# A change to a kernel

A Trainium2 kernel in Tile. Each change is traced through the code before it is run; then its result is given, and at the end why.

## The inputs

From the reference program:

~~~python
D_MODEL = 1024
BATCH = 1
SEQ = 256
DEPTH = 2
HEAD_DIM = 64
Q_BLOCK = 128
MIX_W = 256
N_BRANCH = 4
SB_HEADS = 4
NSA_HEADS = 4
NSA_GATES = 3
CMP_LEN = 32
CMP_STRIDE = 16
SEL_LEN = 64
SEL_TOPK = 16
WINDOW = 512
RET_HEADS = 4
RET_CHUNK = 128
GLA_HEADS = 4
GLA_DK = 32
GLA_DV = 64
GLA_LOWRANK = 16
GLA_TAU = 16.0
GLA_CHUNK = 64
PEER_HEADS = 8
N_KEYS = 128
N_EXPERTS = N_KEYS * N_KEYS
PEER_TOPK = 16
PEER_QDIM = 256
PEER_BLOCK = 128
DN_ALPHA = (2 * DEPTH) ** 0.25
DN_BETA = (8 * DEPTH) ** -0.25
LN_EPS = 1e-5
NEG = -1e30
IN_WIDTHS = (
    MIX_W, MIX_W, MIX_W,
    NSA_HEADS * HEAD_DIM,
    HEAD_DIM, HEAD_DIM, HEAD_DIM, HEAD_DIM, HEAD_DIM, HEAD_DIM,
    NSA_HEADS * NSA_GATES,
    MIX_W, MIX_W, MIX_W, MIX_W,
    GLA_HEADS * GLA_DK, GLA_HEADS * GLA_DK,
    GLA_HEADS * GLA_DV, GLA_HEADS * GLA_DV,
    GLA_LOWRANK,
    N_BRANCH * D_MODEL,
)
IN_TOTAL = sum(IN_WIDTHS)
kernel_name = 'hybrid_sb_nsa_ret_gla_peer_deepnorm'
def setup_inputs(seed: int = 0) -> dict:
    key = jax.random.key(seed)
    ks = jax.random.split(key, 24)
    f32 = jnp.float32
    L = DEPTH
    def nrm(k, shape, scale):
        return jax.random.normal(k, shape, f32) * scale
    return {
        'x': nrm(ks[0], (BATCH, SEQ, D_MODEL), 1.0),
        'ln_in_g': 1.0 + nrm(ks[1], (D_MODEL,), 0.02),
        'ln_in_b': nrm(ks[2], (D_MODEL,), 0.02),
        'w_in': nrm(ks[3], (L, D_MODEL, IN_TOTAL), D_MODEL ** -0.5),
        'nsa_cmp_pos': nrm(ks[4], (L, CMP_LEN, HEAD_DIM), 0.1),
        'nsa_cmp_wk': nrm(ks[5], (L, CMP_LEN * HEAD_DIM, HEAD_DIM), (CMP_LEN * HEAD_DIM) ** -0.5),
        'nsa_cmp_wv': nrm(ks[6], (L, CMP_LEN * HEAD_DIM, HEAD_DIM), (CMP_LEN * HEAD_DIM) ** -0.5),
        'ret_gn_g': 1.0 + nrm(ks[7], (L, MIX_W), 0.02),
        'ret_gn_b': nrm(ks[8], (L, MIX_W), 0.02),
        'gla_w_alpha': nrm(ks[9], (L, GLA_LOWRANK, GLA_HEADS * GLA_DK), GLA_LOWRANK ** -0.5),
        'gla_b_alpha': nrm(ks[10], (L, GLA_HEADS * GLA_DK), 0.1),
        'gla_norm_g': 1.0 + nrm(ks[11], (L, GLA_HEADS * GLA_DV), 0.02),
        'w_branch': nrm(ks[12], (L, N_BRANCH, MIX_W, D_MODEL), DN_BETA * MIX_W ** -0.5),
        'w_out': nrm(ks[13], (L, D_MODEL, D_MODEL), DN_BETA * D_MODEL ** -0.5),
        'ln1_g': 1.0 + nrm(ks[14], (L, D_MODEL), 0.02),
        'ln1_b': nrm(ks[15], (L, D_MODEL), 0.02),
        'peer_wq': nrm(ks[16], (L, D_MODEL, PEER_HEADS * PEER_QDIM), D_MODEL ** -0.5),
        'peer_keys': nrm(ks[17], (L, PEER_HEADS, 2, N_KEYS, PEER_QDIM // 2), (PEER_QDIM // 2) ** -0.5),
        'peer_u': nrm(ks[18], (L, N_EXPERTS, D_MODEL), D_MODEL ** -0.5),
        'peer_v': nrm(ks[19], (L, N_EXPERTS, D_MODEL), DN_BETA * PEER_HEADS ** -0.5),
        'ln2_g': 1.0 + nrm(ks[20], (L, D_MODEL), 0.02),
        'ln2_b': nrm(ks[21], (L, D_MODEL), 0.02),
    }
def setup_inputs(seed=0):
    import zlib
    import numpy as np
    out = dict(_drawn_inputs(seed))
    spreads = {}
    factors = {'nsa_cmp_pos': 5.289,
     'ret_gn_g': 25.381,
     'ret_gn_b': 25.373,
     'gla_w_alpha': 4.853,
     'gla_b_alpha': 8.0,
     'gla_norm_g': 24.595,
     'nsa_cmp_wk': 3.246}
    for name, (base, spread) in spreads.items():
        noise = np.random.default_rng([zlib.crc32(name.encode()), seed]).standard_normal(out[name].shape)
        drawn = base * np.exp(spread * noise) if base else spread * noise
        out[name] = jnp.asarray(drawn.astype(out[name].dtype))
    for name, factor in factors.items():
        out[name] = (out[name] * factor).astype(out[name].dtype)
    return out
~~~

## The kernel

This version passes the check below. Parts that the changes do not touch are left out, as marked.

~~~python
import math
from contextlib import ExitStack, nullcontext
import numpy as np
import concourse.bass as bass
import concourse.tile as tile
from concourse import mybir
from concourse._compat import with_exitstack
F32 = mybir.dt.float32
F32R = mybir.dt.float32r
F16 = mybir.dt.float16
I32 = mybir.dt.int32
U32 = mybir.dt.uint32
# ... lines 13 to 16 left out
P = 128
S = 256
D = 1024
ND = D // P
# ... lines 21 to 23 left out
NEG = -1e30
NB = 128
# ... lines 26 to 31 stand in the diff
    ("glat", 9 * 128), ("ones", 128),
    ("sbmask", 128), ("sbbias", 128), ("negtri", 128), ("negones", 128),
# ... lines 34 to 44 left out
def make_consts():
    c = np.zeros((P, CWID), np.float64)
    def put(name, a):
        o, w = COFF[name]
        c[: a.shape[0], o:o + w] = a.reshape(a.shape[0], w)
    i = np.arange(P)
    s_, t_ = i[:, None], i[None, :]
    strict = (s_ < t_).astype(np.float64)
    put("sbmask", strict)
    put("sbbias", np.where(strict > 0, 0.0, NEG))
    put("negtri", -(s_ >= t_).astype(np.float64))
    put("negones", -np.ones((P, P)))
    ret = np.zeros((P, 4, 256))
    for h in range(4):
        lg = math.log1p(-(2.0 ** (-5.0 - h)))
        dg = np.where(t_ >= s_, np.exp(lg * np.maximum(t_ - s_, 0)), 0.0) * 0.125
        ret[:, h, :128] = dg
        ret[:, h, 128:] = np.exp(lg * (t_ + 128 - s_)) * 0.125
    put("ret", ret)
    glat = np.zeros((P, 9, P))
    for j in range(7):
        m = 1 << j
        ref = (t_ // (2 * m)) * 2 * m + m - 1
        upper = (t_ // m) % 2 == 1
        glat[:, j] = np.where(upper, (s_ > ref) & (s_ <= t_), (s_ > t_) & (s_ <= ref)) / 16.0
    glat[:, 7] = (s_ > t_) / 16.0
    glat[:, 8] = (s_ <= t_) / 16.0
# ... lines 72 to 89 left out
    for j in range(7):
        m = 1 << j
        full = ((s_ // (2 * m)) == (t_ // (2 * m))) & ((s_ // m) % 2 == 0)
# ... lines 93 to 96 left out
def lay_out(x, ln_in_g, ln_in_b, w_in, nsa_cmp_pos, nsa_cmp_wk, nsa_cmp_wv, ret_gn_g, ret_gn_b,
            gla_w_alpha, gla_b_alpha, gla_norm_g, w_branch, w_out, ln1_g, ln1_b,
            peer_wq, peer_keys, peer_u, peer_v, ln2_g, ln2_b):
    A = lambda v: np.ascontiguousarray(np.asarray(v))
    w_in = A(w_in)
    L = w_in.shape[0]
# ... lines 103 to 108 left out
    assert len(cols) == N_T * P
    cols += r(3228, 4096)
    wt = w_in[:, :, cols].reshape(L, ND, P, N_T + 32, P).transpose(0, 3, 2, 1, 4)
    c1 = r(512, 256) + r(1932, 256)
    c2 = r(2700, 256) + r(1216, 64) + r(1344, 64) + r(1408, 12) + r(3212, 16)
    wn1 = w_in[:, :, c1].reshape(L, 4, 2, P, 512).transpose(0, 1, 3, 2, 4)
    wn2 = w_in[:, :, c2].reshape(L, 4, 2, P, 412).transpose(0, 1, 3, 2, 4)
    pos = A(nsa_cmp_pos).reshape(L, 16, 2, 64).transpose(0, 2, 3, 1).reshape(L, P, 16)
    wk = A(nsa_cmp_wk).reshape(L, 16, P, 64).transpose(0, 2, 1, 3)
    wv = A(nsa_cmp_wv).reshape(L, 16, P, 64).transpose(0, 2, 1, 3)
    chan = np.stack([A(ret_gn_g).reshape(L, 2, P), A(ret_gn_b).reshape(L, 2, P),
                     A(gla_norm_g).reshape(L, 2, P)], axis=1).transpose(0, 3, 1, 2)
    wq = A(peer_wq).reshape(L, ND, P, 16, P).transpose(0, 3, 2, 1, 4)[:, 4:]
    wq0 = A(peer_wq)[:, :, :512].reshape(L, 4, 2, P, 512).transpose(0, 1, 3, 2, 4)
    keys = A(peer_keys).transpose(0, 4, 1, 2, 3).reshape(L, P, 16, P)
    u = A(peer_u).reshape(L, NB, P, ND, P).transpose(0, 1, 4, 3, 2)
    v = A(peer_v).reshape(L, NB, P, D)
    consts, masks, small = make_consts()
    d = dict(
        x=A(x).reshape(S, D), ln_in_g=A(ln_in_g), ln_in_b=A(ln_in_b), wt=wt, wn1=wn1, wn2=wn2, pos=pos, wk=wk, wv=wv,
        chan=chan, walpha=A(gla_w_alpha), balpha=A(gla_b_alpha).reshape(L, 1, P),
        wbr=A(w_branch).reshape(L, 4, 2, P, D), wout=A(w_out).reshape(L, ND, P, D),
# ... lines 131 to 135 left out
def trunk(ctx: ExitStack, tc: tile.TileContext, a: dict, out: bass.AP):
    nc = tc.nc
    L = a["wt"].shape[0]
    mm = nc.tensor.matmul
# ... lines 140 to 143 left out
    root = ctx.enter_context(tc.tile_pool(name="root", bufs=1))
    stream = ctx.enter_context(tc.tile_pool(name="stream", bufs=3))
    psr = ctx.enter_context(tc.tile_pool(name="psr", bufs=2, space=PSUM))
    psa = ctx.enter_context(tc.tile_pool(name="psa", bufs=2, space=PSUM))
    psb = [None]
    nx = [None, None]
    def open_nx(l):
        nx[1] = ExitStack()
        nx[0] = nx[1].enter_context(tc.tile_pool(name=f"nx{l}", bufs=1, side="right", reuse_waits="tile"))
# ... lines 153 to 161 left out
    xh = root.tile([P, ND, S], F32R, name="xh")
    xl = root.tile([P, ND, S], F32R, name="xl")
    def bank(name):
        return psr.tile([P, 512], F32, tag="rot", name=name)
    def abank(name):
        return psa.tile([P, 512], F32, tag="att", name=name)
    def two(name):
        return psb[0].tile([P, 2, 512], F32, tag="two", name=name)
    def split(raw, hi, lo, pool=False):
        act(hi, raw, AF.Copy)
# ... lines 172 to 175 left out
    last_lo, last_mm, ln_end = [None], [None], [None]
    def unit(src, shape=(P, D), pool=False, where=None, raws=None):
        raw = (raws or stream).tile(list(shape), F32, tag="raw", name="raw")
        nc.sync.dma_start(raw, src)
        hi = (where or stream).tile(list(shape), F32R, tag="hi", name="hi")
        lo = (where or stream).tile(list(shape), F32R, tag="lo", name="lo")
        split(raw, hi, lo, pool)
        return hi, lo
    def ahead(src, w, pool=False, ks_=range(4)):
        return [unit(src[k2], (P, 2, w), pool and k2 > 1, nx[0] if k2 == 3 else None) for k2 in ks_]
    def rows(us, o, w, ks_=(0, 1, 2, 3), tbs=(0, 1)):
        for tb in tbs:
            sl = slice(tb * P, (tb + 1) * P)
            for k2, (hi, lo) in zip(ks_, us):
                for j in range(2):
                    k = 2 * k2 + j
                    mm(o[:, tb, :w], xh[:, k, sl], hi[:, j, :], start=k == 0, stop=False)
                    mm(o[:, tb, :w], xh[:, k, sl], lo[:, j, :], start=False, stop=False)
                    last_mm[0] = mm(o[:, tb, :w], xl[:, k, sl], hi[:, j, :], start=False, stop=k == ND - 1)
    def three(o, ah, al, bh, bl, start, stop):
        mm(o, ah, bh, start=start, stop=False)
        mm(o, ah, bl, start=False, stop=False)
        return mm(o, al, bh, start=False, stop=stop)
    def tblock(src, o, pool=False, fresh=False):
        hi, lo = unit(src, (P, ND, P), pool)
        if fresh:
            for n, (w, x_) in enumerate(((hi, xh), (lo, xh), (hi, xl))):
                for k in range(ND):
                    last_mm[0] = mm(o, w[:, k, :], x_[:, k, :], start=n == 0 and k == 0, stop=n == 2 and k == ND - 1)
            return
        for k in range(ND):
            last_mm[0] = three(o, hi[:, k, :], lo[:, k, :], xh[:, k, :], xl[:, k, :], k == 0, k == ND - 1)
    def rsqrt_eps(var, shape, tag):
        v = tiny.tile(shape, F32, tag=tag + "v", name=tag + "v")
        nc.gpsimd.tensor_scalar(v, var, EPS, None, op0=ALU.add)
        nc.gpsimd.tensor_tensor(v, v, mhalf[:, :shape[1]], op=ALU.pow)
        return v
    def layer_norm(get, src, g_src, b_src, pool, last=None):
        g = pool.tile([P, D], F32, tag="lng", name="lng", bufs=1)
        b = pool.tile([P, D], F32, tag="lnb", name="lnb", bufs=1)
        for t_, s_ in ((g, g_src), (b, b_src)):
            nc.sync.dma_start(t_, bass.AP(tensor=s_.tensor, offset=s_.offset, ap=[[0, P], [1, D]]))
        def block(tb):
            st = tiny.tile([P, 4, 6], F32, tag="lnst", name="lnst")
            with tc.issue_after(ln_end[0].ins) if tb else nullcontext():
# ... lines 221 to 227 left out
            for k in range(2):
                c = slice(k * 512, k * 512 + 512)
                xt = x_sb[:, tb, c]
                stt(xt, src[:, tb, c], mv[:, 0:1], g[:, c], op0=ALU.subtract, op1=ALU.mult)
                ln_end[0] = stt(xt, xt, rs, b[:, c], op0=ALU.mult, op1=ALU.add)
                if last is not None:
                    nc.sync.dma_start(last[tb * P:(tb + 1) * P, c], xt)
            def turn():
                with tc.issue_after(last_mm[0].ins) if last_mm[0] else nullcontext():
                    for k in range(2):
                        pt = abank("pt")
                        for i in range(4):
                            nc.tensor.transpose(pt[:, i * P:(i + 1) * P], x_sb[:, tb, (4 * k + i) * P:(4 * k + i + 1) * P], identr)
                        ptv = pt.rearrange("p (k t) -> p k t", k=4)
                        h_ = xh[:, 4 * k:4 * k + 4, tb * P:(tb + 1) * P]
                        l_ = xl[:, 4 * k:4 * k + 4, tb * P:(tb + 1) * P]
                        act(h_, ptv, AF.Copy)
                        tt(l_, ptv, h_.bitcast(F32), op=ALU.subtract)
            return turn
# ... lines 247 to 253 left out
    def natural(y, parts, first, last, tbs=(0, 1), at=None):
        for tb in tbs:
            sl = slice(tb * P, (tb + 1) * P)
            head = [(n, c0, c0 + 512) for n in range(len(parts) - 2 if last and tb == 0 else 0) for c0 in (0, 512)]
            for n, c0, c1 in head + [(n, *c) for c in PIECES[tb if last else 0] for n in range(len(head) // 2, len(parts))]:
# ... lines 259 to 263 left out
                last_mm[0] = mm(o, al[:, sl], hi[:, c0:c1], start=False, stop=last and n == len(parts) - 1, skip_group_check=True)
                if at and at[0] == (c0, n):
                    at[1]()
    def accumulators(es, name):
        py = es.enter_context(tc.tile_pool(name=name, bufs=1, space=PSUM, reuse_waits="tile"))
        return [[py.tile([P, 512], F32, name=f"y{tb}{h}") for h in range(2)] for tb in range(2)]
    def mixing(l, us, turn):
        with ExitStack() as es:
            mg = es.enter_context(tc.tile_pool(name=f"mg{l}", bufs=1, side="right"))
            mix = mg.tile([P, ND, S], F32, name="mix")
            mh = mg.tile([P, ND, S], F32R, name="mh")
            ml = mg.tile([P, ND, S], F32R, name="ml")
            eb = es.enter_context(ExitStack())
            psb[0] = eb.enter_context(tc.tile_pool(name=f"psb{l}", bufs=2, space=PSUM, reuse_waits="tile"))
            at = eb.enter_context(tc.tile_pool(name=f"at{l}", bufs=1, reuse_waits="tile"))
            tmp = eb.enter_context(tc.tile_pool(name=f"tmp{l}", bufs=1, reuse_waits="tile"))
# ... lines 280 to 329 stand in the diff
                us = [unit(a["wbr"][l, n, c]) for c in range(2)]
                if n == 2:
                    wo_us.append(unit(a["wout"][l, 0]))
                oh, ol = oT[n]
                per = 2 if n == 2 else 4
                for d0 in range(0, ND, per):
                    if n == 2:
                        o = (bank, abank)[d0 // 2 % 2]("o_p")
                    else:
                        o = two("o_p").rearrange("p r c -> p (r c)")
                    for i in range(per):
                        d = d0 + i
                        for c in range(2):
                            hi, lo = us[c]
# ... lines 344 to 347 left out
                    g_, m_ = gates[n][:, sl, :], mix[:, sl, :]
# ... lines 349 to 355 left out
                first.append(n)
            def stick_breaking():
                ob = abank("ob")
                obv = ob.rearrange("p (j t) -> p j t", j=2)
                for hb in range(2):
                    z = two("z")
                    for par in range(2):
# ... lines 363 to 368 stand in the diff
                    act(e, e, AF.Exp, scale=-1.0)
                    act(e, e, AF.Ln, bias=onec)
                    sp = tmp.tile([P, 2, 384], F32, tag="sbsp", name="sbsp")
                    stt(sp, zv, 0.0, e, op0=ALU.max, op1=ALU.add)
                    for q in (0, 256):
                        tt(sp[:, :, q:q + P], sp[:, :, q:q + P], C("sbmask")[:, None, :].to_broadcast([P, 2, P]), op=ALU.mult)
                    for par in range(2):
# ... lines 376 to 381 stand in the diff
                    act(w[:, :, P:2 * P], z[:, :, P:2 * P], AF.Exp)
                    wd = w.rearrange("p r (j t) -> p r j t", j=3)[:, :, 0::2, :]
                    act(wd, wd, AF.Exp)
                    for par in range(2):
                        rows = slice(64 * par, 64 * par + 64)
                        h = 2 * hb + par
# ... lines 388 to 393 stand in the diff
                for src, nm in ((kc0, "bk"), (vc0, "bv")):
                    b_ = at.tile([P, 16, 15], F32, name=nm)
                    sv = src.rearrange("p (b i j) -> p b i j", b=16, i=8)
                    for j in range(2):
                        rows = slice(64 * j, 64 * j + 64)
                        for i1 in range(2):
                            tt(b_[rows, 8 * i1:8 * i1 + 8, :].rearrange("p i c -> p c i"),
                               sv[rows, i1:i1 + 15, :, j],
                               pos[rows, None, 8 * i1:8 * i1 + 8].to_broadcast([64, 15, 8]), op=ALU.add)
                    blk.append(b_)
                ck = abank("ck")
# ... lines 405 to 415 stand in the diff
                mm(cr[:, :64], C("sel")[:15, :], vc, start=True, stop=True)
                vbd = at.tile([P, 2, P], F32, name="vbd")
# ... lines 418 to 423 stand in the diff
                nc.vector.memset(pc, 0.0)
                for tb in range(2):
                    for h in range(4):
                        base, hb = (h % 2) * 64, h // 2
                        rows = slice(base, base + 64)
# ... lines 429 to 434 stand in the diff
                       cb[:, :, par::2, :], op=ALU.add)
# ... lines 436 to 443 left out
                smv = sm.rearrange("p (b h) -> p b h", b=2)
# ... lines 445 to 459 stand in the diff
                    for tb in range(2):
                        w_ = (tb + 1) * P
                        sc = tmp.tile([P, 4, w_], F32, tag=f"w{2 * tb + 2}", name="nsc")
                        bk = two("nse")
                        bv_ = bk.rearrange("p r (j s) -> p r j s", j=2)
                        for par in range(2):
                            rows = slice(par * 64, par * 64 + 64)
                            for hb in range(2):
# ... lines 468 to 473 stand in the diff
                        for h in range(4):
                            last_exp[0] = act(sc[:, h, :], sc[:, h, :], AF.Exp, bias=mx[:, h:h + 1], accum_out=sm[:, h:h + 1])
# ... lines 476 to 486 stand in the diff
                        mm(obv[par * 64:par * 64 + 64, :, 128:256], vv(1), pT[:, 1, par::2, 128:256], start=False, stop=br == 1, skip_group_check=True)
                out_split(1, obv)
            def finish(n, og, sil_t, gi, bi):
                pt = abank("fpt")
                for tb in range(2):
                    for c in range(2):
                        nc.tensor.transpose(pt[:, (c * 2 + tb) * P:(c * 2 + tb + 1) * P], og[:, tb, c * P:(c + 1) * P], ident)
                y = tmp.tile([P, 2, S], F32, tag="fy", name="fy")
                ptv = pt.rearrange("p (c t) -> p c t", c=2)
                for c in range(2):
                    if bi is not None:
                        ts(y[:, c], ptv[:, c], chan[:, gi, c:c + 1], chan[:, bi, c:c + 1], op0=ALU.mult, op1=ALU.add)
                    else:
                        ts(y[:, c], ptv[:, c], chan[:, gi, c:c + 1], None, op0=ALU.mult)
                tt(y, y, sil_t, op=ALU.mult)
                out_split(n, y)
            def retention():
                dc = C("ret").rearrange("p (h t) -> p h t", h=4)
                o = abank("ro")
                ov = o.rearrange("p (b h d) -> p b h d", b=2, h=4)
                for hb in range(2):
                    z = two("rz")
                    for par in range(2):
# ... lines 510 to 515 stand in the diff
                    tt(w[:, :, 256:384], z[:, :, 256:384], dc[:, hs, 0:128], op=ALU.mult)
                    for par in range(2):
                        h = 2 * hb + par
                        vv = lambda sb: v1[:, sb, 256 + h * 64:256 + (h + 1) * 64]
# ... lines 520 to 525 stand in the diff
                st = tiny.tile([P, 8, 6], F32, tag="rst", name="rst")
                mv = tiny.tile([P, 8, 2], F32, tag="rmv", name="rmv")
                for g in range(8):
                    nc.vector.bn_stats(st[:, g, :], ogv[:, g, :])
                    nc.vector.bn_aggr(mv[:, g, :], st[:, g, :])
# ... lines 531 to 537 stand in the diff
                    sl = slice(tb * P, (tb + 1) * P)
                    mm(x0[:, sl], lrT[:, sl], wal, start=True, stop=False)
                    mm(x0[:, sl], C("ones")[:1, :], bal, start=False, stop=True)
                e = tmp.tile([P, S], F32, tag="gae", name="gae")
                act(e, x0[:, :S], AF.Abs)
                act(e, e, AF.Exp, scale=-1.0)
# ... lines 544 to 549 stand in the diff
                for tb in range(2):
                    sl = slice(tb * P, (tb + 1) * P)
                    f = tmp.tile([P, 8, P], F32, tag="w4", name="gf")
                    fa, fb = abank("gfa"), abank("gfb")
                    mm(fa, ls[:, tb, :], T[:, 0:4, :].rearrange("p j t -> p (j t)"), start=True, stop=True)
                    mm(fb[:, 0:384], ls[:, tb, :], T[:, 4:7, :].rearrange("p j t -> p (j t)"), start=True, stop=True)
                    mm(fb[:, 384:512], ls[:, tb, :], T[:, 7 + tb, :], start=True, stop=True)
# ... lines 557 to 562 stand in the diff
                def upper(ap, j):
                    return ap.rearrange("p (g u r) -> p g u r", u=2, r=1 << j)[:, :, 1, :]
                def level(big, c0, tb, hs, j):
                    m = 1 << j
                    for hi_, h in enumerate(hs):
                        rows = slice(32 * h, 32 * h + 32)
                        mm(big[:, hi_, c0:c0 + 64].rearrange("p (g r) -> p g r", r=m), kf[tb][rows, j, :], upper(qf[tb][rows, j, :], j),
# ... lines 570 to 575 left out
                for hp in range(2):
                    hs = (2 * hp, 2 * hp + 1)
                    for tb in range(2):
                        sl = slice(tb * P, (tb + 1) * P)
                        big = two("big")
                        for hi_, h in enumerate(hs):
# ... lines 582 to 588 stand in the diff
                    big = two("big2")
                    for tb in range(2):
                        level(big, 64 * tb, tb, hs, 6)
# ... lines 592 to 597 stand in the diff
                o = abank("go")
                ov = o.rearrange("p (b h d) -> p b h d", b=2, h=4)
                for h in range(4):
                    vv = lambda sb: v2[:, sb, h * 64:(h + 1) * 64]
# ... lines 602 to 607 stand in the diff
                nc.vector.tensor_reduce(ms, sq, axis=AX.X, op=ALU.add)
                ts(ms, ms, 1.0 / 64, None, op0=ALU.mult)
                rs = rsqrt_eps(ms, [P, 8], "gn")
# ... lines 611 to 620 stand in the diff
                w = sum(COFF[n][1] for n in GROUPS[k])
                t_ = at.tile([P, w], F32, name="cs" + k)
                nc.sync.dma_start(t_, a["consts"][:, o:o + w])
                for n in GROUPS[k]:
                    cst[n] = t_[:, COFF[n][0] - o:COFF[n][0] - o + COFF[n][1]]
            C = lambda n: cst[n]
            ident = identr
            load_consts("a")
# ... lines 629 to 638 left out
            for tb in range(2):
                nc.tensor.transpose(pl[:16, tb * P:(tb + 1) * P], v2[:, tb, 396:412], identr)
            act(lrT, pl[:16, :S], AF.Copy)
            ng = at.tile([P, 2, 12], F32, name="ng")
# ... lines 643 to 693 stand in the diff
            y = accumulators(es, f"pyo{l}")
            wo = es.enter_context(tc.tile_pool(name=f"wo{l}", bufs=ND - 1, reuse_waits="tile"))
            wr = es.enter_context(tc.tile_pool(name=f"wr{l}", bufs=4, reuse_waits="tile"))
            ln = layer_norm(*residual(y), a["ln1_g"][l], a["ln1_b"][l], mg2)
            us = wo_us + [unit(a["wout"][l, k], pool=k % 2 == 1, where=wo, raws=wr) for k in range(1, ND)]
            parts = [(mh[:, k, :], ml[:, k, :], *us[k]) for k in range(ND)]
            us = ahead(a["wq0"][l], 512)
            natural(y, parts, True, True, (0,))
            natural(y, parts, True, True, (1,), ((512, 2), ln(0)))
            return us, ln(1)
    def experts(l, us, turn, last):
        with ExitStack() as es:
            ep = es.enter_context(tc.tile_pool(name=f"ep{l}", bufs=1, reuse_waits="tile"))
# ... lines 707 to 711 left out
            def expert_act(e2, B, pool):
                o = bank("o_u")
                for i in range(2):
                    tblock(a["u"][l, 2 * e2 + i], o[:, i * S:(i + 1) * S], pool and i == 1)
                j = e2 % Q
                act(B[:, 2 * j:2 * j + 2, :], o.rearrange("p (j t) -> p j t", j=2), AF.Gelu)
            with ExitStack() as es2:
                kp = es2.enter_context(tc.tile_pool(name=f"kp{l}", bufs=1, reuse_waits="tile"))
# ... lines 720 to 722 left out
                def advance(budget):
                    with tc.issue_after(last_lo[0].ins):
                        while steps and budget > 0:
# ... lines 726 to 728 left out
                def top16(v_, i_, s_, n, tag):
# ... lines 730 to 732 left out
                    def second():
                        s2 = kp.tile([P, n], F32, tag=tag, name=tag, bufs=2)
# ... lines 735 to 738 left out
                psx = es2.enter_context(tc.tile_pool(name=f"psx{l}", bufs=1, space=PSUM, reuse_waits="tile"))
# ... lines 740 to 742 left out
                def turn_q(tb):
# ... lines 744 to 746 left out
                    act(qs[0][:, tb], pt.rearrange("p (j t) -> p j t", j=4), AF.Copy)
                def scores(g):
                    for tb in range(2):
# ... lines 750 to 753 left out
                        sc = kp.tile([P, 4, P], F32, tag="sc", name="sc", bufs=8)
                        act(sc, s_.rearrange("p (j n) -> p j n", j=4), AF.Copy)
                        for j in range(4):
                            h, p_ = (4 * g + j) // 2, j % 2
                            steps.extend(top16(tv[:, tb, h, p_, :], ti[:, tb, h, p_, :], sc[:, j, :], P, "s2"))
                rows(us[:3], o0, 512, tbs=(0,))
                turn()
                rows(us[3:], o0, 512, (3,), (0,))
                rows(us, o0, 512, tbs=(1,))
                qn = kp.tile([P, 2, 512], F32, name="qn")
                qs[0] = kp.tile([P, 2, 4, P], F32, name="q0")
                for tb in range(2):
                    act(qn[:, tb], o0[:, tb], AF.Copy)
                later = [lambda: turn_q(0), lambda: turn_q(1), lambda: scores(0)]
                for g in range(4):
                    kts[g] = kp.tile([P, 4, P], F32, tag="kt", name="kt", bufs=3)
                    nc.sync.dma_start(kts[g], a["keys"][l, :, 4 * g:4 * g + 4, :])
                    qs.setdefault(g, [])
                    for jp in range(2 if g else 0):
                        o = bank("o_q")
                        for i in range(2):
                            tblock(a["wq"][l, 4 * (g - 1) + 2 * jp + i], o[:, i * S:(i + 1) * S], i == 1)
                            if later:
                                with tc.issue_after(last_mm[0].ins):
                                    later.pop(0)()
                            advance(1.3)
                        q = kp.tile([P, 2, S], F32, tag="q", name="q", bufs=3)
                        act(q, o.rearrange("p (j t) -> p j t", j=2), AF.Copy)
                        qs[g].append(q)
                    if g:
                        later.append(lambda g=g: scores(g))
                    else:
                        nx[1].close()
                bp0 = eb.enter_context(tc.tile_pool(name=f"bp{l}", bufs=1, side="right", reuse_waits="tile"))
# ... lines 788 to 793 left out
                cv = kp.tile([P, 16, NCAND], F32, name="cv")
# ... lines 795 to 798 left out
                pos, rank, f1, f2 = full("bpf"), full("rank"), full("f1"), full("f2")
# ... lines 800 to 802 left out
                def cand(dst, src, o, a0, na, nb_):
                    return lambda: tt(dst[:, :, o:o + na * nb_].rearrange("p g (i j) -> p g i j", i=na),
                                      src[:, :, 0, a0:a0 + na, None].to_broadcast([P, 16, na, nb_]),
                                      src[:, :, 1, None, 0:nb_].to_broadcast([P, 16, na, nb_]), op=ALU.add)
                rest.append((0.8, prep))
                o = 0
                for a0, na, nb_ in ((0, 1, 16), (1, 1, 8), (2, 1, 5), (3, 1, 4), (4, 1, 3), (5, 3, 2), (8, 8, 1)):
                    rest.append((0.2, cand(cv, tvv, o, a0, na, nb_)))
                    o += na * nb_
                for g in range(16):
                    rest += top16(bv[:, g, :], bp[:, g, :], cv[:, g, :], NCAND, "c2")
# ... lines 814 to 826 left out
                    def f():
                        d = kp.tile([P, 16, 16], F32, tag="walk", name="walk", bufs=4)
                        stt(d, src, float(at_), diff, op0=ALU.is_ge, op1=ALU.mult)
                        tt(acc, acc, d, op=ALU.add)
                    return f
                def run_of(at_, n):
                    def f():
                        d = kp.tile([P, 16, 16], F32, tag="walk", name="walkr", bufs=4)
                        ts(d, pos, float(at_), float(n), op0=ALU.is_ge, op1=ALU.mult)
                        tt(rank, rank, d, op=ALU.subtract)
# ... lines 837 to 847 left out
                wide = lambda k, j: df[:, :, k, j:j + 1].to_broadcast([P, 16, 16])
# ... lines 849 to 875 left out
            ep2 = es.enter_context(tc.tile_pool(name=f"ep2{l}", bufs=1, reuse_waits="tile"))
# ... lines 877 to 901 left out
            def outputs(e2s, pool, where):
# ... lines 903 to 909 left out
                if len(e2s) > 1:
                    natural(y, parts, False, True, (0,))
                    turn = ln(0)
# ... lines 913 to 926 left out
            vq = es.enter_context(tc.tile_pool(name=f"vq{l}", bufs=4, side="right", reuse_waits="tile"))
# ... lines 928 to 930 left out
            us = None if last is not None else ahead(a["wn2"][l + 1], 412)
            return us, outputs([2 * Q - 2, 2 * Q - 1], vq, vq)
    with ExitStack() as es0:
# ... lines 934 to 940 left out
        us = ahead(a["wn2"][0], 412, True, (0,))
# ... lines 942 to 944 left out
        with tc.issue_after(ln_end[0].ins):
            turn = ln0(1)
    for l in range(L):
        us, turn = experts(l, *mixing(l, us, turn), out if l == L - 1 else None)
# ... lines 949 to 961 left out
~~~

## The check

Each version is built for the chip and then run in the instruction-level simulator with its race detector on. The run must end, and the outputs must be finite and agree with the reference within bounds. A version can fail by a data race, a semaphore race, a deadlock, NaN or inf, wrong values, a read of memory that it has not written, or a refusal by the build. The simulator fills memory that was never written with NaN and refuses most reads of bytes that still belong to an earlier tile. Tile gives a tile its slot at its first write; tiles of one tag take their slots in the order in which the code first writes them, while other ready work may be reordered; a deadlock over slots is found when the kernel is built.

## Change 1, to the kernel above

~~~diff
--- before.py
+++ after.py
@@ -26,6 +26,8 @@
 RUNS = [16, 8, 5, 4, 3, 2, 2, 2] + [1] * 8
 NCAND = sum(RUNS)
 N_T = 18
+GCUT = 2
+RATE = 1.3
 PIECES = (((0, 512), (512, 1024)), ((0, 512), (512, 768), (768, 1024)))
 GSCALE = 2.0 ** 15
 _parts = [
@@ -280,50 +282,54 @@
             late = eb.enter_context(tc.tile_pool(name=f"late{l}", bufs=1, reuse_waits="tile"))
             last_exp = [None]
             tc.keep_in_program_order(nc.scalar.preload_act_table_set("natural_log_exp_and_others"))
-            def proj_pair(b0, n, dst, scale=1.0, func=AF.Copy):
-                o = bank("o_t")
-                for j in range(n):
-                    tblock(a["wt"][l, b0 + j], o[:, j * S:(j + 1) * S])
-                act(dst, o[:, :n * S].rearrange("p (j t) -> p j t", j=n) if n > 1 else o[:, :S], func, scale=scale)
+            def proj(b0, dst, scale=1.0):
+                n = dst.shape[1] if len(dst.shape) == 3 else 1
+                o = []
+                def step(j):
+                    if j == 0:
+                        o.append(bank("o_t"))
+                    tblock(a["wt"][l, b0 + j], o[0][:, j * S:(j + 1) * S])
+                    if j == n - 1:
+                        act(dst, o[0][:, :n * S].rearrange("p (j t) -> p j t", j=n) if n > 1 else o[0][:, :S], AF.Copy, scale=scale)
+                return [lambda j=j: step(j) for j in range(n)]
             def new(name, n=2):
                 return at.tile([P, n, S] if n > 1 else [P, S], F32, name=name)
             v1 = at.tile([P, 2, 512], F32, name="v1")
             v2 = at.tile([P, 2, 412], F32, name="v2")
-            def nchunk(src, dst, w, us=None):
-                o = two("o_n")
-                if us:
-                    rows(us, o, w, tbs=(0,))
-                    turn()
-                    rows(us, o, w, tbs=(1,))
-                else:
-                    for ks_ in ((0, 1), (2, 3)):
-                        rows([unit(src[k2], (P, 2, w)) for k2 in ks_], o, w, ks_)
-                act(dst, o[:, :, :w], AF.Copy)
+            def interleave(dense, thin, rate):
+                due = 0.0
+                for d in dense:
+                    d()
+                    due += rate
+                    with tc.issue_after(last_mm[0].ins):
+                        while due >= 1 and next(thin, 0) != 0:
+                            due -= 1
+                with tc.issue_after(last_mm[0].ins):
+                    for _ in thin:
+                        pass
             def silu(raw):
                 sg = tmp.tile([P, 2, S], F32, tag="sg", name="sg")
                 with tc.issue_after(last_exp[0].ins):
                     act(sg, raw, AF.Sigmoid)
                 nc.gpsimd.tensor_tensor(raw, raw, sg, op=ALU.mult)
-            def proj(b0, n, nm, scale=1.0):
-                t_ = new(nm, n)
-                proj_pair(b0, n, t_, scale)
-                return t_
             oT = {}
             def out_split(n, src):
                 hi = late.tile([P, 2, S], F32R, tag="oh", name="oh", bufs=3)
                 lo = late.tile([P, 2, S], F32R, tag="ol", name="ol", bufs=3)
                 split(src, hi, lo)
                 oT[n] = (hi, lo)
-            gates = {}
-            def gate_blocks(n, js=range(4)):
-                if js[0] == 0:
-                    gates[n] = late.tile([P, ND, S], F32, tag="gates", name="gates", bufs=2)
-                for j in js:
-                    o = bank("o_m")
-                    for i in range(2):
-                        tblock(a["wt"][l, N_T + 8 * n + 2 * j + i], o[:, i * S:(i + 1) * S])
-                    with tc.issue_after(last_exp[0].ins):
-                        act(gates[n][:, 2 * j:2 * j + 2, :], o.rearrange("p (j t) -> p j t", j=2), AF.Sigmoid)
+            gates, ends = {}, {}
+            def gate_steps(n, func=AF.Sigmoid):
+                gates[n] = late.tile([P, ND, S], F32, tag="gates", name="gates", bufs=2)
+                o = []
+                def step(j):
+                    if j % 2 == 0:
+                        o.append(bank("o_m"))
+                    tblock(a["wt"][l, N_T + 8 * n + j], o[-1][:, (j % 2) * S:(j % 2 + 1) * S])
+                    if j % 2:
+                        with tc.issue_after(last_exp[0].ins) if func is AF.Sigmoid else nullcontext():
+                            act(gates[n][:, j - 1:j + 1, :], o[-1].rearrange("p (j t) -> p j t", j=2), func)
+                return [lambda j=j: step(j) for j in range(ND)]
             first = []
             wo_us = []
             def merge(n):
@@ -363,6 +369,7 @@
                         rows = slice(64 * par, 64 * par + 64)
                         mm(z[:, par, 0:256], sbk[rows, hb, 0:128], sbq[rows, hb, :], start=True, stop=True)
                         mm(z[:, par, 256:384], sbk[rows, hb, 128:256], sbq[rows, hb, 128:256], start=False, stop=True, skip_group_check=True)
+                    yield
                     zv = z[:, :, 0:384]
                     e = tmp.tile([P, 2, 384], F32, tag="sbe", name="sbe")
                     act(e, zv, AF.Abs)
@@ -376,6 +383,7 @@
                         mm(z[:, par, 0:256], C("negtri"), sp[:, par, 0:256], start=False, stop=False, skip_group_check=True)
                         mm(z[:, par, 128:256], C("negones"), sp[:, par, 256:384], start=False, stop=False, skip_group_check=True)
                         mm(z[:, par, 256:384], C("negtri"), sp[:, par, 256:384], start=False, stop=True, skip_group_check=True)
+                    yield
                     w = e
                     for q in (0, 256):
                         tt(w[:, :, q:q + P], z[:, :, q:q + P], C("sbbias")[:, None, :].to_broadcast([P, 2, P]), op=ALU.add)
@@ -388,6 +396,7 @@
                         vv = lambda sb: v1[:, sb, h * 64:(h + 1) * 64]
                         mm(obv[rows, hb, :], vv(0), w[:, par, 0:256], start=True, stop=False)
                         mm(obv[rows, hb, 128:256], vv(1), w[:, par, 256:384], start=False, stop=True)
+                    yield
                 out_split(0, obv)
             def nsa():
                 blk = []
@@ -405,11 +414,13 @@
                 for i in range(16):
                     mm(ck[:64, :15], wk[:, i, :], blk[0][:, i, :], start=i == 0, stop=i == 15)
                 kcT = at.tile([P, 15], F32, name="kcT")
+                yield
                 act(kcT[:64, :], ck[:64, :15], AF.Copy)
                 nc.sync.dma_start(kcT[64:, :], kcT[:64, :])
                 cv = abank("cv")
                 for i in range(16):
                     mm(cv[:15, :64], blk[1][:, i, :], wv[:, i, :], start=i == 0, stop=i == 15)
+                yield
                 vc = at.tile([15, 64], F32, name="vc")
                 act(vc, cv[:15, :64], AF.Copy)
                 cr = abank("cr")
@@ -418,6 +429,7 @@
                 nc.vector.memset(vbd, 0.0)
                 for h in range(4):
                     act(vbd[32 * h:32 * h + 32, h // 2, (h % 2) * 64:(h % 2) * 64 + 64], cr[32 * h:32 * h + 32, :64], AF.Copy)
+                yield
                 ce = two("ce")
                 E, O = ce[:, 0, :], ce[:, 1, :]
                 pc = at.tile([P, 2, 4, 32], F32, name="pc")
@@ -429,6 +441,7 @@
                         bk = (E, O)[h % 2]
                         c0 = (tb * 2 + hb) * 16
                         mm(bk[:, c0:c0 + 15], nq[rows, hb, tb * P:(tb + 1) * P], kcT[rows, :], start=True, stop=True)
+                yield
                 cb = C("cmpb").rearrange("p (b h c) -> p b h c", b=2, h=4)
                 for par, bk in enumerate((E, O)):
                     tt(pc[:, :, par::2, 0:15], bk[:, 0:64].rearrange("p (b h c) -> p b h c", b=2, h=2)[:, :, :, 0:15],
@@ -445,15 +458,18 @@
                 tt(smv, smv, ng[:, :, 0::3], op=ALU.mult)
                 tt(smv, smv, C("anyc")[:, :, None].to_broadcast([P, 2, 4]), op=ALU.mult)
                 tt(pcv[:, :, 0:15], pcv[:, :, 0:15], sm[:, :, None].to_broadcast([P, 8, 15]), op=ALU.mult)
+                yield
                 pt = abank("cpt")
                 for tb in range(2):
                     nc.tensor.transpose(pt[:, tb * P:(tb + 1) * P], pc[:, tb].rearrange("p h c -> p (h c)"), ident)
                 pcT = at.tile([P, S], F32, name="pcT")
                 act(pcT, pt[:, :S], AF.Copy)
+                yield
                 ob = abank("nob")
                 obv = ob.rearrange("p (j t) -> p j t", j=2)
                 for hb in range(2):
                     mm(obv[:, hb, :], vbd[:, hb, :], pcT, start=hb == 0, stop=False, skip_group_check=True)
+                yield
                 nd = C("nd")
                 for br, kT in enumerate((ks, kw)):
                     pT = tmp.tile([P, 2, 4, S], F32, tag="w8", name="npT")
@@ -468,6 +484,7 @@
                                 mm(bv_[:, par, hb, 0:w_], nq[rows, hb, tb * P:(tb + 1) * P], kT[rows, 0:w_], start=True, stop=True)
                         for h in range(4):
                             stt(sc[:, h, :], nd[:, 256 - w_:], 2.0 ** (-2.0 * (h + 1)), bv_[:, h % 2, h // 2, 0:w_], op0=ALU.mult, op1=ALU.add)
+                        yield
                         mx = tiny.tile([P, 4], F32, tag="nmx", name="nmx")
                         nc.vector.tensor_reduce(mx, sc, axis=AX.X, op=ALU.max, negate=True)
                         sm = tiny.tile([P, 4], F32, tag="nsm", name="nsm")
@@ -476,11 +493,13 @@
                         nc.vector.reciprocal(sm, sm)
                         tt(sm, sm, ng[:, tb, br + 1::3], op=ALU.mult)
                         tt(sc, sc, sm[:, :, None].to_broadcast([P, 4, w_]), op=ALU.mult)
+                        yield
                         for sb in range(tb + 1):
                             bk = abank("npt")
                             for h in range(4):
                                 nc.tensor.transpose(bk[:, h * P:(h + 1) * P], sc[:, h, sb * P:(sb + 1) * P], ident)
                             act(pT[:, sb, :, tb * P:(tb + 1) * P], bk.rearrange("p (h t) -> p h t", h=4), AF.Copy)
+                    yield
                     for par in range(2):
                         vv = lambda sb: v2[:, sb, 256 + 64 * br:320 + 64 * br]
                         mm(obv[par * 64:par * 64 + 64, :, :], vv(0), pT[:, 0, par::2, :], start=False, stop=False, skip_group_check=True)
@@ -510,6 +529,7 @@
                         rows = slice(64 * par, 64 * par + 64)
                         mm(z[:, par, 0:256], rk[rows, hb, 0:128], rq[rows, hb, :], start=True, stop=True)
                         mm(z[:, par, 256:384], rk[rows, hb, 128:256], rq[rows, hb, 128:256], start=True, stop=True)
+                    yield
                     w = tmp.tile([P, 2, 384], F32, tag="sbe", name="rw")
                     hs = slice(2 * hb, 2 * hb + 2)
                     tt(w[:, :, 0:256], z[:, :, 0:256], dc[:, hs, :], op=ALU.mult)
@@ -520,6 +540,7 @@
                         mm(ov[:, 0, h, :], w[:, par, 0:128], vv(0), start=True, stop=True)
                         mm(ov[:, 1, h, :], w[:, par, 128:256], vv(0), start=True, stop=False)
                         mm(ov[:, 1, h, :], w[:, par, 256:384], vv(1), start=False, stop=True)
+                yield
                 og = tmp.tile([P, 2, 4, 64], F32, tag="og", name="og")
                 act(og, ov, AF.Copy)
                 ogv = og.rearrange("p b h d -> p (b h) d")
@@ -531,7 +552,7 @@
                 rs = rsqrt_eps(mv[:, :, 1], [P, 8], "gn")
                 tt(ogv, ogv, mv[:, :, 0:1].to_broadcast([P, 8, 64]), op=ALU.subtract)
                 tt(ogv, ogv, rs[:, :, None].to_broadcast([P, 8, 64]), op=ALU.mult)
-                return lambda: finish(2, og.rearrange("p b h d -> p b (h d)"), silr, 0, 1)
+                ends[2] = lambda: finish(2, og.rearrange("p b h d -> p b (h d)"), silr, 0, 1)
             def gla():
                 x0 = abank("ga")
                 for tb in range(2):
@@ -544,6 +565,7 @@
                 act(e, e, AF.Ln, bias=onec)
                 ls = at.tile([P, 2, P], F32, name="ls")
                 stt(ls.rearrange("p b k -> p (b k)"), x0[:, :S], 0.0, e, op0=ALU.min, op1=ALU.subtract)
+                yield
                 T = C("glat").rearrange("p (j t) -> p j t", j=9)
                 qkf = [late.tile([P, 2, 8, P], F32, tag="gates", name=nm, bufs=2) for nm in ("qf", "kf")]
                 qf, kf = ([t_[:, tb] for tb in range(2)] for t_ in qkf)
@@ -557,6 +579,7 @@
                     act(f[:, 0:4, :], fa.rearrange("p (j t) -> p j t", j=4), AF.Exp)
                     act(f[:, 4:8, :], fb.rearrange("p (j t) -> p j t", j=4), AF.Exp)
                     tt(qf[tb], f, gq[:, None, sl].to_broadcast([P, 8, P]), op=ALU.mult)
+                    yield
                     tt(kf[tb], f, gk[:, None, sl].to_broadcast([P, 8, P]), op=ALU.mult)
                 atts = [at.tile([P, 4, P], F32, name=f"att{tb}") for tb in range(2)]
                 atto = at.tile([P, 4, P], F32, name="atto")
@@ -582,7 +605,10 @@
                             rows = slice(32 * h, 32 * h + 32)
                             mm(big[:, hi_, 0:P], gk[rows, sl], gq[rows, sl], start=True, stop=True, tile_position=(32 * h, 0))
                         for j in range(6):
+                            if j == GCUT:
+                                yield
                             level(big, P + 64 * j, tb, hs, j)
+                        yield
                         tt(atts[tb][:, 2 * hp:2 * hp + 2, :], big[:, :, 0:P], ident[:, None, :].to_broadcast([P, 2, P]), op=ALU.mult)
                         for j in range(6):
                             place(big, P + 64 * j, tb, hs, j)
@@ -592,6 +618,7 @@
                     for hi_, h in enumerate(hs):
                         rows = slice(32 * h, 32 * h + 32)
                         mm(big[:, hi_, P:2 * P], kf[0][rows, 7, :], qf[1][rows, 7, :], start=True, stop=True, tile_position=(32 * h, 0))
+                    yield
                     for tb in range(2):
                         place(big, 64 * tb, tb, hs, 6)
                     act(atto[:, 2 * hp:2 * hp + 2, :], big[:, :, P:2 * P], AF.Copy)
@@ -602,6 +629,7 @@
                     mm(ov[:, 0, h, :], atts[0][:, h, :], vv(0), start=True, stop=True)
                     mm(ov[:, 1, h, :], atts[1][:, h, :], vv(1), start=True, stop=False)
                     mm(ov[:, 1, h, :], atto[:, h, :], vv(0), start=False, stop=True)
+                yield
                 sq = tmp.tile([P, 8, 64], F32, tag="w2", name="gsq")
                 act(sq, o.rearrange("p (g d) -> p g d", g=8), AF.Square)
                 ms = tiny.tile([P, 8], F32, tag="gms", name="gms")
@@ -611,10 +639,15 @@
                 og = tmp.tile([P, 2, 4, 64], F32, tag="og", name="og2")
                 tt(og.rearrange("p b h d -> p (b h) d"), o.rearrange("p (g d) -> p g d", g=8),
                    rs[:, :, None].to_broadcast([P, 8, 64]), op=ALU.mult)
-                return lambda: finish(3, og.rearrange("p b h d -> p b (h d)"), silg, 2, None)
-            nchunk(None, v2, 412, us)
-            gk = proj(0, 1, "gk")
-            gq = proj(1, 1, "gq", 32 ** -0.5)
+                ends[3] = lambda: finish(3, og.rearrange("p b h d -> p b (h d)"), silg, 2, None)
+            o_n = two("o_n")
+            rows(us, o_n, 412, tbs=(0,))
+            turn()
+            rows(us, o_n, 412, tbs=(1,))
+            act(v2, o_n[:, :, :412], AF.Copy)
+            gk, gq = new("gk", 1), new("gq", 1)
+            for f in proj(0, gk) + proj(1, gq, 32 ** -0.5):
+                f()
             cst = {}
             def load_consts(k):
                 o = COFF[GROUPS[k][0]][0]
@@ -643,51 +676,66 @@
             act(ng, v2[:, :, 384:396], AF.Exp, scale=-1.0)
             ts(ng, ng, 1.0, None, op0=ALU.add)
             nc.vector.reciprocal(ng, ng)
-            end = gla()
-            sbk = proj(2, 2, "sbk")
-            sbq = proj(4, 2, "sbq", 0.125)
-            load_consts("b")
-            nchunk(a["wn1"][l], v1, 512)
-            stick_breaking()
-            end_gla = end
-            load_consts("c")
+            sbk, sbq, nq, rk, rq, silg, silr = (new(n) for n in ("sbk", "sbq", "nq", "rk", "rq", "gr", "rg"))
+            kv, kk = new("kv", 1), new("kk", 1)
+            kc0, vc0, ks, kw = (new(n, 1) for n in ("kc0", "vc0", "ks", "kw"))
             wk = tmp.tile([P, 16, 64], F32, tag="w8", name="wk")
-            nc.sync.dma_start(wk, a["wk"][l])
             wv = tmp.tile([P, 16, 64], F32, tag="w4", name="wv")
-            nc.sync.dma_start(wv, a["wv"][l])
             pos = at.tile([P, 16], F32, name="pos")
-            nc.sync.dma_start(pos, a["pos"][l])
-            kv = proj(6, 1, "kv")
-            kk = proj(7, 1, "kk")
-            halves = {}
-            for nm, src, r0 in (("kc0", kv, 0), ("vc0", kv, 64), ("ks", kk, 0), ("kw", kk, 64)):
-                t_ = new(nm, 1)
-                for q in (0, 64):
-                    nc.sync.dma_start(t_[q:q + 64, :], src[r0:r0 + 64, :])
-                halves[nm] = t_
-            kc0, vc0, ks, kw = (halves[n] for n in ("kc0", "vc0", "ks", "kw"))
-            nq = proj(8, 2, "nq", 0.125)
-            nsa()
-            load_consts("d")
-            rk = proj(10, 2, "rk")
-            rq = proj(12, 2, "rq")
-            silg = proj(16, 2, "gr")
-            silr = proj(14, 2, "rg")
-            end = retention()
+            o1 = []
+            def wide(k2):
+                if k2 == 0:
+                    o1.append(two("o_n"))
+                rows([unit(a["wn1"][l, k2], (P, 2, 512))], o1[0], 512, (k2,))
+                if k2 == 3:
+                    act(v1, o1[0], AF.Copy)
+            def halves():
+                for t_, src, r0 in ((kc0, kv, 0), (vc0, kv, 64), (ks, kk, 0), (kw, kk, 64)):
+                    for q in (0, 64):
+                        nc.sync.dma_start(t_[q:q + 64, :], src[r0:r0 + 64, :])
+                load_consts("d")
+            def loads():
+                load_consts("b")
+                load_consts("c")
+                nc.sync.dma_start(wk, a["wk"][l])
+                nc.sync.dma_start(wv, a["wv"][l])
+                nc.sync.dma_start(pos, a["pos"][l])
+            def both(f, g):
+                return lambda: (f(), g())
+            dense = proj(2, sbk) + proj(4, sbq, 0.125)
+            dense[1] = both(dense[1], loads)
+            dense += [lambda k2=k2: wide(k2) for k2 in range(4)]
+            dense += proj(6, kv) + proj(7, kk)
+            dense[-1] = both(dense[-1], halves)
+            dense += proj(8, nq, 0.125) + proj(10, rk) + proj(12, rq) + proj(16, silg) + proj(14, silr)
+            def thin():
+                for f in (gla, stick_breaking, nsa, retention):
+                    yield from f()
+                    if f is gla:
+                        dense_3.extend(gate_steps(3, AF.Copy))
+            dense_3 = []
+            def all_dense():
+                yield from dense
+                assert dense_3
+                yield from dense_3
+            interleave(all_dense(), thin(), RATE)
             silu(silg)
             silu(silr)
-            gate_blocks(3)
+            with tc.issue_after(last_exp[0].ins):
+                act(gates[3], gates[3], AF.Sigmoid)
             with tc.issue_after(last_mm[0].ins):
-                end_gla()
-            gate_blocks(0)
+                ends[3]()
+            run = lambda fs: [f() for f in fs]
+            run(gate_steps(0))
             merge(3)
-            gate_blocks(1)
+            run(gate_steps(1))
             merge(0)
-            gate_blocks(2, (0, 1))
+            g2 = gate_steps(2)
+            run(g2[:4])
             with tc.issue_after(last_mm[0].ins):
-                end()
+                ends[2]()
             merge(1)
-            gate_blocks(2, (2, 3))
+            run(g2[4:])
             merge(2)
             eb.close()
             mg2 = es.enter_context(tc.tile_pool(name=f"mg2{l}", bufs=1, reuse_waits="tile"))
~~~

### Trace

1. Diff in order.
   - Constants `GCUT = 2`, `RATE = 1.3`.
   - `proj_pair`/`nchunk`/old `proj` become `proj`, a list of steps over one `rot` bank.
   - `interleave` is new; `gate_blocks` becomes `gate_steps` (`gates` tag, `late`, bufs=2, `rot` banks).
   - `yield` lines are added to `stick_breaking`, `nsa`, `retention`, `gla`; their ends go into `ends[2]`, `ends[3]`.
   - `o_n` becomes a direct `two` tile (tag `two`, bufs=2).
   - `sbk` to `kw` are declared early in `at`; `wk` (tag `w8`) and `wv` (tag `w4`) in `tmp`.
   - `loads` and `halves` ride on dense steps; `thin` chains the four branches; gate 3 is copied, then passed through Sigmoid later.

2. Step counts. Dense: 2 (sbk) + 2 (sbq) + 4 (wide) + 1 + 1 (kv, kk) + 2 each for nq, rk, rq, silg, silr = 20, then 8 gate steps, 28 in all. Yields: `gla` 1 + 2 + 2×(4+1) + 1 = 14; `stick_breaking` 6; `nsa` 7 + 2×5 = 17; `retention` 3; 40 in all. Advances total about floor(1.3·d): d=1 gives 1, d=2 gives 2, d=12 gives 15, d=17 gives 22, d=28 gives 36; the final `for _ in thin` drains the rest. `next(thin, 0) != 0` is true for a yielded None, so each advance subtracts one.

3. Are producers ahead of consumers? `stick_breaking` starts at advance 15, at d=12; `sbk` and `sbq` are written by d=4. `v1` ends at d=8, and its first read is in advance 17, after d=13. `nsa` starts at advance 21, about d=17; `kc0`, `vc0`, `ks`, `kw` are filled at d=10, `nq` at d=12, and `pos` at d=2. `retention` starts at advance 38, after `rk` and `rq` at d=16. Which constants sit in which group is left out, but b, c and d are loaded by d=10. No unwritten read appears here.

4. Does `assert dense_3` hold? Dense is exhausted after d=20, with 25 or 26 advances made; `gla` ends in advance 15, which extends `dense_3`. It holds. `gates[3]` is first written at the second gate step, d=22, after `qf` and `kf` have had their last reads in the code (advance 13 or so), so the two `gates` slots pose no cycle.

5. Tag `two`: `o1` is held from d=5 to d=8 while `gla` holds one `big`. Each `big` has its last read before the next is written, so at most two are live with two slots. `nsa` already holds `nob` while several `npt` tiles rotate in the two-slot `att` tag, so slots come from what is free rather than by a fixed rotation. This closes.

6. Now tag `w4` in `tmp`, opened as `tc.tile_pool(name=f"tmp{l}", bufs=1, ...)`: one slot. Its users are `wv = tmp.tile([P, 16, 64], F32, tag="w4", name="wv")`, in `gla` `f = tmp.tile([P, 8, P], F32, tag="w4", name="gf")`, and `sc` in `nsa` for tb=1. Formerly `gla()` ran to its end, so both `gf` tiles came and went before `wv` was loaded. What is the order now?
   - d=1: `dense[0]` runs; due=1.3; advance 1 runs `gla` to the yield after `ls`. No `gf` yet.
   - d=2: `dense[1] = both(dense[1], loads)`, so the tblock runs and then `nc.sync.dma_start(wv, a["wv"][l])`. This is the first write of `wv`, and it takes the only `w4` slot.
   - Still d=2: due=1.6; advance 2 enters the tb=0 pass: `fa, fb = abank("gfa"), abank("gfb")`, three matmuls, and `act(f[:, 0:4, :], fa..., AF.Exp)`, the first write of `gf`.
   The first-write order is therefore wv, gf(0), gf(1), and the slot rule keeps that order.

7. When is `wv` released? Its last reader is `mm(cv[:15, :64], blk[1][:, i, :], wv[:, i, :], ...)` in `nsa`, in advance 22. The Exp into `gf`(0) has to wait for that matmul. Can the matmul be scheduled ahead, since ready work may be reordered? It writes `cv = abank("cv")`, tag `att`, and `psa` has bufs=2. In code order `gfa` and `gfb` precede `cv` (also `go`, `ob` and `ck`). `gfa` and `gfb` hold both `att` slots once `ga` is freed, and both are read only by the two Exps into `f`. So neither is freed until `gf` has its slot.

8. The cycle: Exp into `gf`(0) needs slot `w4`; `w4` needs the `cv` matmul; that matmul needs an `att` slot after `gfa` and `gfb`; those need the Exp into `gf`(0). Is there an escape by a third `att` slot or a second `w4` slot? `bufs=2` and `bufs=1` rule both out, and the tile requests give no override. Could `wv`'s DMA fall behind `gf`? Tiles of one tag are first written in code order, so no. Even apart from `att`, `atts`, `go` and `ob` in front of `cv` depend on `qf` from `f`. The Trainium skill's page on debugging hangs names an unsatisfiable set of dependencies as a kernel-level cause of hangs; that is the shape here.

9. Tag `w8`: `wk` is written at d=2 and read at advance 21; the other printed user, `npT`, comes later in `nsa`. `place` is left out, so its use of tags cannot be seen. The printed tags give no second cycle. Operands are unchanged in kind: Copy and Sigmoid on ScalarE from PSUM or SBUF, and DMAs between HBM and SBUF or within SBUF.

10. Weighing: reads follow their writers in the code, and `two`, `att` and `gates` alone close. The `w4` cycle is present in layer 0 on every schedule, because it follows from the order of first writes, and it is found while slots are assigned, before anything is simulated. The forecast is a deadlock at build over the single `w4` slot between `wv` and `gf`.

Verdict before the run: it deadlocks (chance of passing: 4 in 100).

### Result

The version deadlocked.

~~~text
DeadlockException: Deadlock detected!
Tile gf_429 (needed by I-435, InstActivation from kernel.py::579) is waiting for a slot of tag 'w4' of pool 'tmp0' (bufs=1); all of that tag's slots are held by wv_345.
Tile gfa_471 (needed by I-473, InstMatmult from kernel.py::576) is waiting for a slot of tag 'att' of pool 'psa' (bufs=2); all of that tag's slots are held by gfa_430, gfb_431.
Tile o_m_1450 (needed by I-1457, InstMatmult from kernel.py::198) is waiting for a slot of tag 'rot' of pool 'psr' (bufs=2); all of that tag's slots are held by o_m_1276, o_m_1352.
Tile hi_1598 (needed by I-1600, InstActivation from kernel.py::173) is waiting for a slot of tag 'hi' (without tag= or offset=, a tile's tag is its name) of pool 'stream' (bufs=3); all of that tag's slots are held by hi_1453, hi_1495, hi_1542.
Tile raw_1795 (needed by I-1796, InstDMACopy from kernel.py::181) is waiting for a slot of tag 'raw' (without tag= or offset=, a tile's tag is its name) of pool 'stream' (bufs=3); all of that tag's slots are held by raw_1596, raw_1733, raw_1763.
If the tiles on a line above must be live at the same time, raise bufs= for their tag or give some of them another tag.
  line 1006, in kernel: with tile.TileContext(nc) as tc:
~~~

## Trying a fix

Steps 6 to 8 found it: `wv_345` holds the one `w4` slot that `gf_429` needs, while `gfa_430` and `gfb_431` hold both `att` slots. The repair must put the write of `wv` after both `gf` tiles; the end of `gla` guarantees this at any RATE.

~~~diff
--- before.py
+++ after.py
@@ -698,6 +698,4 @@
                 load_consts("b")
                 load_consts("c")
-                nc.sync.dma_start(wk, a["wk"][l])
-                nc.sync.dma_start(wv, a["wv"][l])
                 nc.sync.dma_start(pos, a["pos"][l])
             def both(f, g):
@@ -713,4 +711,6 @@
                     yield from f()
                     if f is gla:
+                        nc.sync.dma_start(wk, a["wk"][l])
+                        nc.sync.dma_start(wv, a["wv"][l])
                         dense_3.extend(gate_steps(3, AF.Copy))
             dense_3 = []
~~~

The `w4` order becomes gf(0), gf(1), wv, then the tb=1 `sc`, each read out before the next is written, and `wk` still precedes `npT` in `w8`. Both loads precede `nsa`. No tile grows. `og2` waits for `ends[3]` while `ro` holds one `att` slot, but `fpt` can take the other, as before the change. The remaining risk is a fault in left-out lines or one that the build stop hid. Chance of passing: 86 in 100.

The patched version passed the check.

The pass confirms that writing `wv` after `gla` cures the fault; the patched version was not run on a chip. It gives up the early loads: `wk` and `wv` go from dense step 2 to step 12, where advance 15 ends `gla`. Moving `wk` was not tested alone. "The repair must" is too strong: the message also offers a larger `bufs=` or another tag, and neither was tried. `halves`, on step 10, is another place at this RATE. "`og2` waits for `ends[3]`" is inexact: retention's `og` waits for it, since it reads `og2`.

## Why change 1 failed

The deciding rule is Tile's, as given with the check: a slot is given at the first write, and the first writes of one tag keep code order. In the original kernel the same tags were safe because `gla()` had run to its end, with both `gf` tiles written and read, before the `wv` load stood in the code.

On a chip. The build stops while the instructions are being ordered, so no program exists and nothing reaches a chip.

The trace in hindsight. The forecast was right. Step 6 decided it, with steps 7 and 8 closing the cycle.

Step 8 is false where "`atts`, `go` and `ob` in front of `cv` depend on `qf` from `f`": `ob` belongs to `stick_breaking` and is filled from `v1` and `w`, so it needs an `att` slot but not `qf`. The cycle stands without it.

Step 3 has the first read of `v1` "in advance 17, after d=13"; floor(1.3 × 13) is 16, so advance 17 comes at d=14, still after d=8.

Step 1 is false in saying that `nchunk` becomes `proj` over a `rot` bank: its work goes to `wide` and to the printed `rows` calls, both into `two` tiles. The forecast does not rest on it.

The counts of 28 dense steps and 40 yields recount correctly. Step 9 could not see `place`. The patched version shows that the other tags build, `w8` only with the `wk` load moved as well.

To carry over. When straight-line branches are turned into interleaved generators, list for every tag the new order of first writes, and check that the last reader of a tile that holds a slot does not depend on a later tile that waits for that slot, whether directly or through the slots of a second tag such as the PSUM banks. A tag with one slot is only the tightest case.
